# A change to a kernel

A Trainium2 kernel in Tile. Each change is traced through the code before it is run; then its result is given, and at the end why.

## The inputs

From the reference program:

~~~python
D_MODEL = 1024
BATCH = 1
SEQ = 512
DEPTH = 1
DEC_BATCH = 8
DEC_SEQ = 1
PAST_LEN = 256
PAGE_SIZE = 128
HEAD_DIM = 64
DN_HEADS = 8
NSA_HEADS = 8
NSA_KV_HEADS = 2
NSA_GROUP = NSA_HEADS // NSA_KV_HEADS
DN_WIDTH = DN_HEADS * HEAD_DIM
NSA_WIDTH = NSA_HEADS * HEAD_DIM
MIX_WIDTH = DN_WIDTH + NSA_WIDTH
CONV_WIDTH = 4
DN_CONV_DIM = 3 * DN_WIDTH
DN_CHUNK = 64
CMP_BLOCK = 64
SEL_BLOCK = 64
TOP_N = 16
N_LOCAL_BLOCKS = 2
WINDOW = 512
CMP_HIDDEN = 128
Q_BLOCK = 128
NSA_KV_KINDS = 6
MEM_LEN = 256
MEM_HEADS = 4
MEM_HEAD_DIM = D_MODEL // MEM_HEADS
D_FF = 4 * D_MODEL
RMS_EPS = 1e-6
FORCE_SCORE = 1e3
NEG_INF = -1e30
ATTN_SCALE = HEAD_DIM ** -0.5
OFF_DN_QKV = 0
OFF_DN_Z = OFF_DN_QKV + DN_CONV_DIM
OFF_DN_B = OFF_DN_Z + DN_WIDTH
OFF_DN_A = OFF_DN_B + DN_HEADS
OFF_NSA_Q = OFF_DN_A + DN_HEADS
OFF_NSA_KV = OFF_NSA_Q + NSA_WIDTH
OFF_NSA_G = OFF_NSA_KV + NSA_KV_KINDS * NSA_KV_HEADS * HEAD_DIM
IN_COLS = OFF_NSA_G + 3 * NSA_HEADS
~~~

The reference program's inputs, by name, type and shape:

~~~text
x_prompt: float32 [1, 512, 1024]
x_sample: float32 [8, 1, 1024]
mem_prompt: float32 [1, 256, 1024]
cache_nsa_kv: float32 [1, 20, 128, 4, 2, 64]
cache_win_kv: float32 [1, 8, 256, 2, 2, 64]
cache_mem_kv: float32 [1, 8, 256, 2, 4, 256]
state_dn_conv: float32 [1, 8, 3, 1536]
state_dn_rec: float32 [1, 8, 8, 64, 64]
page_table: int32 [8, 2]
ln_mix: float32 [1, 1024]
w_in: float32 [1, 1024, 3368]
dn_conv_w: float32 [1, 4, 1536]
dn_a_log: float32 [1, 8]
dn_dt_bias: float32 [1, 8]
dn_norm: float32 [1, 64]
cmp_pe: float32 [1, 2, 64, 64]
cmp_w1: float32 [1, 2, 4096, 128]
cmp_b1: float32 [1, 2, 128]
cmp_w2: float32 [1, 2, 128, 64]
w_out: float32 [1, 1024, 1024]
ln_mem: float32 [1, 1024]
ln_memkv: float32 [1, 1024]
w_mem_q: float32 [1, 1024, 1024]
w_mem_kv: float32 [1, 1024, 2048]
w_mem_o: float32 [1, 1024, 1024]
ln_ffn: float32 [1, 1024]
w_up: float32 [1, 1024, 4096]
w_down: float32 [1, 4096, 1024]
ln_final: float32 [1024]
~~~

## The kernel

This version passes the check below. Parts that the changes do not touch are left out, as marked.

~~~python
from contextlib import ExitStack
import numpy as np
import concourse.bass as bass
from concourse import mybir
F32 = mybir.dt.float32
F32R = mybir.dt.float32r
BF16 = mybir.dt.bfloat16
I32 = mybir.dt.int32
AF = mybir.ActivationFunctionType
ALU = mybir.AluOpType
AX = mybir.AxisListType
TILE = dict(schedule_with_timeline_sim=True)
# ... lines 13 to 47 left out
def win_columns():
    q0, k0, v0, z0, kv0 = 0, 512, 1024, 1536, 2576
    tiles = []
# ... lines 51 to 64 left out
def layout(i):
# ... lines 66 to 68 left out
    def panels(w):
# ... lines 70 to 72 left out
    xp, xs = a["x_prompt"][0], a["x_sample"][:, 0]
    o["xa"] = fm(xp[:256])
    o["xb"] = fm(np.concatenate([xp[256:], xs], 0))
    o["xm"] = fm(a["mem_prompt"][0])
    w = a["w_in"][0]
    o["w_in"] = np.stack([panels(w[:, c])[0, 0] for _, c in win_columns()])
    o["w_bag"] = w[:, bag_columns()].reshape(8, 128, 40).transpose(1, 0, 2)
    wo = a["w_out"][0]
    rows = list(range(512))
    for h in nsa_heads():
        rows += dims(512 + 64 * h, 64)
    o["w_out"] = panels(wo[rows])[0]
    o["w_mq"] = panels(a["w_mem_q"][0])[0]
    o["w_mo"] = panels(a["w_mem_o"][0])[0]
    o["w_mk"] = panels(a["w_mem_kv"][0][:, :1024])[0]
    o["w_mv"] = a["w_mem_kv"][0][:, 1024:].reshape(4, 2, 128, 2, 512).transpose(3, 0, 2, 1, 4)
    o["w_up"] = panels(a["w_up"][0])[0]
    o["w_dn"] = panels(a["w_down"][0])
# ... lines 91 to 94 left out
    al = np.tile(a["dn_a_log"][0][None, :], (128, 4))
    dt = np.tile(a["dn_dt_bias"][0][None, :], (128, 4))
    o["small"] = np.concatenate(
        g + [a["cmp_b1"][0].T, np.concatenate([dnn, dnn])[:, None], cw, cs, al, dt], 1)
# ... lines 99 to 102 left out
    npg = pages.shape[0]
# ... lines 104 to 106 left out
    o["pages"] = np.concatenate([cmp_, skt, sv], 1)
    o["page_table"] = np.tile(a["page_table"].reshape(1, 16), (128, 1))
    win = a["cache_win_kv"][0]
    o["wkt"] = win[:, :, 0].transpose(2, 3, 0, 1).reshape(128, 8, 256)
    o["wv"] = win[:, :, 1].reshape(8, 2, 128, 128).transpose(2, 0, 1, 3)
# ... lines 112 to 116 left out
    return {k: np.ascontiguousarray(v) for k, v in o.items()}
# ... lines 118 to 122 left out
def unlayout(r):
    y = np.concatenate([r["ya"], r["yb"]], 2).transpose(2, 1, 0).reshape(520, 1024)
    kv = r["kvp"].reshape(6, 2, 64, 520).transpose(3, 0, 1, 2)
    win_s = np.concatenate([r["win_s"].reshape(8, 255, 2, 2, 64), kv[512:, 4:][:, None]], 1)[None]
# ... lines 127 to 131 left out
    out = (
        y[:512].reshape(1, 512, 1024), y[512:].reshape(8, 1, 1024),
        kv[:512, :4].reshape(1, 1, 512, 4, 2, 64), kv[:512, 4:].reshape(1, 1, 512, 2, 2, 64),
        np.concatenate([mk, mv], 1).reshape(1, 1, 256, 2, 4, 256),
        cv[:3].reshape(1, 1, 3, 1536), rp,
        kv[512:, :4].reshape(1, 8, 1, 4, 2, 64), win_s,
        np.concatenate([cs, cv[3:].reshape(8, 1, 1536)], 1).reshape(1, 8, 3, 1536),
        r["rec_s"].transpose(2, 1, 0, 3).reshape(1, 8, 8, 64, 64),
    )
    return tuple(np.ascontiguousarray(x) for x in out)
class Build:
    def __init__(self, tc, I, O, dbg=None):
        self.tc, self.nc, self.I, self.O, self.dbg = tc, tc.nc, I, O, dbg
# ... lines 145 to 148 left out
    def mm(self, out, lhsT, rhs, start=True, stop=True):
        self.nc.tensor.matmul(out, lhsT, rhs, start=start, stop=stop, skip_group_check=True)
    def copy(self, out, in_):
        self.flip ^= 1
        if self.flip:
            self.nc.scalar.copy(out, in_)
        else:
            self.nc.vector.tensor_copy(out, in_)
    def transpose(self, out, in_):
        k = in_.shape[0]
        self.nc.tensor.transpose(out, in_, self.ident[:k, :k])
    def psum(self, tag):
        t = self.ps.tile([128, 512], F32, tag=tag, name=f"ps_{tag}", bufs=1 if tag in "om" else 2)
        return t
    def split(self, hi, lo, x):
        self.nc.scalar.copy(hi, x)
        self.nc.vector.tensor_tensor(lo, x, hi.bitcast(F32), op=ALU.subtract)
    def panel(self, src):
# ... lines 167 to 174 stand in the diff
    def mm3(self, out, ahi, alo, bhi, blo, start, stop):
        self.mm(out, ahi, bhi, start=start, stop=False)
        self.mm(out, ahi, blo, start=False, stop=False)
        self.mm(out, alo, bhi, start=False, stop=stop)
    def gemm(self, w, x, n, k0=8):
        hi, lo = w
        ps = self.psum("g")
        m = hi.shape[2]
# ... lines 183 to 189 stand in the diff
        ws = [(j, self.panel(panels[j])) for j in js]
        for h in range(2):
            for j, w in ws:
                done(j, h, self.gemm(w, xs[h], HN[h]))
    def ssq(self, acc, c, x, n, eng=None):
        nc = self.nc
        eng = eng or nc.gpsimd
        if c == 0:
            nc.scalar.activation(acc[:, :n], x, AF.Square)
# ... lines 199 to 201 left out
        eng.tensor_tensor(acc[:, :n], acc[:, :n], sq[:, :n], op=ALU.add)
    def rstd(self, acc, n, tag="t"):
        nc = self.nc
        ps = self.psum(tag)
        self.mm(ps[:, :n], self.ones[:], acc[:, :n])
# ... lines 207 to 210 left out
    def normed(self, x, n, r, gain, hi, lo):
        nc = self.nc
        for c in range(8):
            y = self.tp.tile([128, 264], F32, tag="xn", name="xn", bufs=3)
# ... lines 215 to 217 left out
            self.split(hi[:, c, :], lo[:, c, :], y[:, :n])
# ... lines 219 to 222 left out
    def run(self):
        tc, nc, I = self.tc, self.nc, self.I
        with ExitStack() as es:
            pool = lambda **k: es.enter_context(tc.tile_pool(**k))
            self.cp = pool(name="cp", bufs=1)
            self.xp = pool(name="xp", bufs=1)
            self.xnp = pool(name="xnp", bufs=1)
            self.wp = pool(name="wp", bufs=3)
            self.tp = pool(name="tp", bufs=2)
            self.ps = pool(name="ps", bufs=2, space=bass.MemoryType.PSUM)
            self.dp = pool(name="dp", bufs=1, space=bass.MemoryType.DRAM)
            self.setup()
            self.mixers()
            self.rest()
    def setup(self):
        nc, I, cp = self.nc, self.I, self.cp
# ... lines 239 to 241 left out
        for c in range(0, 8, 2):
            nc.sync.dma_start(self.xh[0][:, c:c + 2, :], I["xa"][:, c:c + 2, :])
        small = self.small = cp.tile([128, S_COLS], F32, name="small")
        nc.sync.dma_start(small[:], I["small"])
        for c in range(0, 8, 4):
            nc.sync.dma_start(self.xh[1][:, c:c + 4, :], I["xb"][:, c:c + 4, :])
        cst = self.cst = cp.tile([128, C_COLS], F32, name="cst")
        nc.sync.dma_start(cst[:], I["consts"])
# ... lines 250 to 259 left out
        self.xn = []
        for h in range(2):
            n = HN[h]
            acc = self.tp.tile([128, 264], F32, tag="ssq", name="ssq")
            for c in range(8):
                self.ssq(acc, c, self.xh[h][:, c, :], n, nc.vector)
            r = self.rstd(acc, n)
            hl = self.xhl(h)
            self.normed(self.xh[h], n, r, 0, *hl)
            self.xn.append(hl)
    def mixers(self):
        tc, nc, I, O = self.tc, self.nc, self.I, self.O
        with ExitStack() as es:
# ... lines 273 to 276 left out
            tiles = win_columns()
            names = [n for n, _ in tiles]
            panels = [I["w_in"][j] for j in range(len(tiles))]
            self.alloc_dn()
            self.zs = self.mp.tile([128, 4, 8], F32, name="zs")
            self.nq = self.mp.tile([128, 4, 520], F32, name="nq")
            self.nk = {b: self.mp.tile([128, 520], F32, name=f"nk{b}") for b in ("s", "w")}
            self.nv = {b: self.mp.tile([128, 4, 128], F32, name=f"nv{b}") for b in ("s", "w")}
            self.vnew = {b: self.mp.tile([8, 128], F32, name=f"vn{b}") for b in ("s", "w")}
            def done(j, h, ps):
                n = names[j]
                if n == "bag":
                    self.bag(h, ps)
                elif n in ("ck", "cv"):
                    self.cmp_tile("ck cv".split().index(n), h, ps)
                elif n[0] in "kqv" and n[1].isdigit():
                    self.dn_tile(n[0], int(n[1]), h, ps)
                elif n[0] == "z":
                    self.z_tile(int(n[1]), h, ps)
                elif n[:2] == "nq":
                    r = int(n[2])
                    t0 = 256 * h
                    nc.scalar.activation(self.nq[:, r, t0:t0 + HN[h]], ps, AF.Copy, scale=0.125)
                else:
                    self.kv_tile(n, h, ps)
            names.append("bag")
            panels.append(I["w_bag"])
            def run(*tiles):
                self.gemm_group(panels, [names.index(t) for t in tiles], self.xn, done)
            run("bag", "k0", "k1")
            self.dn_decay()
            run("ck", "cv")
            run("k2", "k3")
            self.cmp_hidden(0)
            self.cmp_blocks(1)
            run("q0", "q1")
            run("q2", "q3")
# ... lines 314 to 316 left out
            run("v0", "v1")
            run("v2", "v3")
            run("sk", "wk")
            run("sv", "wv")
            self.dn_samples()
            run("nq0", "nq1")
# ... lines 323 to 336 stand in the diff
        pg = mp.tile([128, 16], I32, name="pg")
        nc.sync.dma_start(pg[:], I["page_table"])
        self.idx = mp.tile([128, 16], I32, name="idx")
        nc.vector.tensor_scalar(self.idx[:], pg[:], 128.0, self.cst[:, C_PP:C_PP + 1], op0=ALU.mult, op1=ALU.add)
        self.w2 = mp.tile([128, 2, 64], F32, name="w2")
        nc.sync.dma_start(self.w2[:], I["w2"])
    def gather(self, out, k, off):
        self.nc.gpsimd.indirect_dma_start(
            out=out, out_offset=None, in_=self.I["pages"],
            in_offset=bass.IndirectOffsetOnAxis(ap=self.idx[:, k:k + 1], axis=0), element_offset=off)
    def cmp_tile(self, kind, h, ps):
        t0 = 256 * h
        if h == 0:
            self.kvt = getattr(self, "kvt", {})
            self.kvt[kind] = self.ap.tile([128, 520], F32, tag="kv", name="kv")
        self.copy(self.kvt[kind][:, t0:t0 + HN[h]], ps)
# ... lines 353 to 356 left out
    def cmp_blocks(self, kind):
        nc = self.nc
        kv = self.kvt[kind]
        G = self.G = self.xp.tile([128, 81, 32], F32, tag="x", name="G")
        src = kv[:, 0:512].rearrange("p (b k r) -> p b k r", b=8, r=2)
        for g in range(2):
            for par in range(2):
                self.copy(G[64 * par:64 * par + 64, 8 * g:8 * g + 8, :], src[64 * g:64 * g + 64, :, :, par])
        nc.gpsimd.dma_start(G[:, 16, :], self.I["pe"][kind])
        for k in range(16):
            self.gather(G[:, 17 + 4 * k:21 + 4 * k, :].rearrange("p a b -> p (a b)"), k, 128 * kind)
    def cmp_hidden(self, kind):
        nc, mp, ap, G = self.nc, self.mp, self.ap, self.G
        ps1 = self.psum("m")
        for q in range(4):
            w = self.wp.tile([128, 8, 128], F32, tag="raw", name="w1", bufs=2)
            nc.sync.dma_start(w[:], self.I["w1"][kind, q])
# ... lines 374 to 382 left out
        if kind == 0:
# ... lines 384 to 388 left out
            for g in range(2):
                p = slice(64 * g, 64 * g + 64)
# ... lines 391 to 405 left out
    def kv_tile(self, n, h, ps):
        nc, ap = self.nc, self.ap
        t0 = 256 * h
        br = n[0]
        kind = {"sk": 2, "sv": 3, "wk": 4, "wv": 5}[n]
        if n[1] == "k":
            dst = self.nk[br]
        else:
            if h == 0:
                self.kvt[kind] = ap.tile([128, 520], F32, tag="kv", name="kv")
            dst = self.kvt[kind]
        self.copy(dst[:, t0:t0 + HN[h]], ps)
# ... lines 418 to 420 left out
        if n[1] == "v":
# ... lines 422 to 424 left out
            self.copy(self.nv[br][:].rearrange("p c f -> p (c f)"), pt[:])
# ... lines 426 to 445 left out
    def bag(self, h, ps):
        nc, mp, sm = self.nc, self.mp, self.small
        if h == 0:
            self.bt = self.ap.tile([128, 520], F32, tag="pre", name="bt", bufs=3)[0:40]
# ... lines 450 to 477 left out
        self.be = mp.tile([128, 2, 32], F32, name="be")
# ... lines 479 to 488 left out
    def alloc_dn(self):
        mp = self.mp
        self.qk = [mp.tile([128, 2, 2, 512], F32, tag=f"qk{i}", name=f"qk{i}") for i in range(2)]
        self.vt = mp.tile([128, 4, 512], F32, name="vt")
        self.kt = mp.tile([128, 4, 512], F32, name="kt")
        self.P = mp.tile([128, 4, 8, 128], F32, name="P")
# ... lines 495 to 500 left out
    def dn_tile(self, kind, j, h, ps):
        nc, ap, sm = self.nc, self.ap, self.small
        ct = {"q": 0, "k": 4, "v": 8}[kind] + j
        if h == 0:
            self.pre = getattr(self, "pre", {})
            pre = self.pre[ct] = ap.tile([128, 515], F32, tag="pre", name="pre", bufs=3)
# ... lines 507 to 509 left out
        pre = self.pre.pop(ct)
# ... lines 511 to 513 left out
        acc = ap.tile([128, 512], F32, tag="acc", name="acc")
# ... lines 515 to 522 left out
        if kind == "v":
            src = acc[:]
        else:
# ... lines 526 to 530 left out
            src = []
# ... lines 532 to 553 left out
                G = ap.tile([128, 4, 128], F32, tag="DT", name="GT")
# ... lines 555 to 560 left out
    def dn_mats(self):
        nc, ap, P = self.nc, self.ap, self.P
        self.aqd = self.dp.tile([4, 128, 8, 128], F32, name="aqd")
        for c in range(4):
            AQ = ap.tile([128, 8, 128], F32, tag=("nb", "Xs")[c % 2], name="AQ", bufs=1)
            qT, kT = (self.qk[c // 2][:, c % 2, i, :] for i in range(2))
            for g in range(2):
                for e in range(2):
# ... lines 569 to 574 left out
                    hs = slice(4 * g + e, 4 * g + 4, 2)
                    nc.vector.tensor_tensor(AQ[:, hs, :], pk[:, 256:512].rearrange("p (a i) -> p a i", a=2), P[:, c, hs, :], op=ALU.mult)
                    for a in range(2):
                        h = 4 * g + 2 * a + e
                        nc.vector.scalar_tensor_tensor(P[:, c, h, :], pk[:, 128 * a:128 * a + 128], self.sg[:, c, h:h + 1],
                                                       P[:, c, h, :], op0=ALU.mult, op1=ALU.mult)
            nc.gpsimd.dma_start(self.aqd[c], AQ[:])
    def dn_solve(self):
        nc, ap = self.nc, self.ap
        P = self.P[:].rearrange("p c h i -> p (c h) i")
        nb = ap.tile([128, 32, 32], F32, tag="nb", name="nb", bufs=1)
        X = ap.tile([128, 32, 32], F32, tag="Xs", name="Xs", bufs=1)
        blk = [slice(32 * b, 32 * b + 32) for b in range(4)]
        for s in blk:
            nc.vector.transpose(nb[s], P[s, :, s].rearrange("p c i -> p i c"))
# ... lines 590 to 592 left out
        for j in range(31):
# ... lines 594 to 596 left out
            nc.gpsimd.tensor_tensor(tv, nb[:, j + 1:32, j].unsqueeze(2).to_broadcast([128, n, m]),
                                    X[:, j, 0:m].unsqueeze(1).to_broadcast([128, n, m]), op=ALU.mult)
            nc.gpsimd.tensor_tensor(X[:, j + 1:32, 0:m], X[:, j + 1:32, 0:m], tv, op=ALU.subtract)
        for s in blk:
            nc.vector.transpose(P[s, :, s].rearrange("p c i -> p i c"), X[s])
        self.X = X
    def dn_double(self):
        nc, ap, X = self.nc, self.ap, self.X
        P = self.P[:].rearrange("p c h i -> p (c h) i")
        blk = [slice(32 * b, 32 * b + 32) for b in range(4)]
        XB = ap.tile([128, 32, 32], F32, tag="nb", name="XB", bufs=1)
        for s in blk[:3]:
            nc.vector.transpose(XB[s].rearrange("p c j -> p j c"), X[s].rearrange("p i j -> p j i"))
        Y = ap.tile([64, 32, 32], F32, tag="Xs", name="Y", bufs=1)
        nc.scalar.copy(Y[0:32], XB[0:32])
        for k0 in (0, 16):
            for lo in (0, 64):
                pt, pu = self.psum("s"), self.psum("t")
                p, u = (t[:].rearrange("p (c i) -> p c i", c=16) for t in (pt, pu))
                ts = ap.tile([128, 16, 32], F32, tag="acc", name="ts")
                a, b = slice(lo, lo + 32), slice(lo + 32, lo + 64)
                for k in range(16):
                    self.mm(p[b, k, :], P[a, k0 + k, b], XB[a, k0 + k, :])
                self.copy(ts[b], p[b])
                for k in range(16):
                    self.mm(u[a, k, :], ts[b, k, :], P[b, k0 + k, b])
                    if lo == 0:
                        self.mm(u[b, k, :], P[b, k0 + k, b], ts[b, k, :])
                nc.vector.tensor_scalar(P[a, k0:k0 + 16, b], u[a], -1.0, None, op0=ALU.mult)
                if lo == 0:
                    nc.vector.tensor_scalar(Y[b, k0:k0 + 16, :], u[b], -1.0, None, op0=ALU.mult)
        for k1 in (0, 8, 16, 24):
            pt, pu = self.psum("s"), self.psum("t")
            p, u = (t[:].rearrange("p (c i) -> p c i", c=8) for t in (pt, pu))
            ts = ap.tile([128, 8, 64], F32, tag="acc", name="ts2")
            for k in range(8):
                self.mm(p[64:128, k, 0:32], P[0:64, k1 + k, 64:128], Y[0:64, k1 + k, :])
            for k in range(8):
                self.mm(p[64:128, k, 32:64], P[32:64, k1 + k, 64:128], XB[32:64, k1 + k, :])
            self.copy(ts[64:128], p[64:128])
            for k in range(8):
                self.mm(u[0:64, k, :], ts[64:128, k, :], P[64:128, k1 + k, 64:128])
            nc.vector.tensor_scalar(P[0:64, k1:k1 + 8, 64:128], u[0:64], -1.0, None, op0=ALU.mult)
    def head_norm(self, o, P, H, out):
        nc, ap = self.nc, self.ap
        q = ap.tile([128, 512], F32, tag="sgm", name="hq")
        qv = q[:P, 0:64 * H].rearrange("p (h d) -> p h d", h=H)
        m = ap.tile([128, 8], F32, tag="hm", name="hm", bufs=2)
        nc.gpsimd.tensor_tensor(qv, o, o, op=ALU.mult)
        nc.vector.tensor_reduce(m[:P, 0:H], qv, axis=AX.X, op=ALU.add)
        nc.scalar.activation(m[:P, 0:H], m[:P, 0:H], AF.Ln, bias=self.eps[:P, 0:1], scale=1.0 / 64)
        nc.scalar.activation(m[:P, 0:H], m[:P, 0:H], AF.Exp, scale=-0.5)
        nc.vector.tensor_tensor(out, o, m[:P, 0:H].unsqueeze(2).to_broadcast([P, H, 64]), op=ALU.mult)
    def dn_chain(self):
        nc, ap, mp = self.nc, self.ap, self.mp
# ... lines 652 to 656 left out
        def state(c):
            rr = self.vt[:, c, :]
            if c:
                qT, kT = (self.qk[c // 2][:, c % 2, i, :] for i in range(2))
                pk, pq = self.psum("s"), self.psum("t")
                for ps, x in ((pk, kT), (pq, qT)):
                    for p in range(4):
                        self.mm(ps[:, 128 * p:128 * p + 128], x[:, 128 * p:128 * p + 128], S[:, p, :])
                r = ap.tile([128, 512], F32, tag="pre", name="cr", bufs=3)
# ... lines 666 to 671 stand in the diff
                    nc.gpsimd.tensor_tensor(sv, sv, self.ex[r0, 2, c, e:8:2].unsqueeze(2).to_broadcast([64, 4, 64]), op=ALU.mult)
            pv = self.psum("s")
            for h in range(8):
# ... lines 675 to 680 stand in the diff
                self.mm(pu[p0:p0 + 64, 64 * (h // 2):64 * (h // 2) + 64], self.kt[:, c, 64 * h:64 * h + 64], v[:, 64 * h:64 * h + 64])
            for e in range(2):
                r0 = slice(64 * e, 64 * e + 64)
                sv = S[r0, :, 64 * e:64 * e + 64]
                uv = pu[r0, 0:256].rearrange("p (a d) -> p a d", a=4)
                if c:
                    nc.vector.tensor_tensor(sv, sv, uv, op=ALU.add)
                else:
                    nc.vector.tensor_copy(sv, uv)
            if c:
                q = qe[c] = ap.tile([128, 512], F32, tag="pre", name="cq", bufs=3)
                nc.vector.tensor_tensor(h8(q[:]), h8(pq[:]), bc(self.ex[:, 0, c, :]), op=ALU.mult)
        def output(c):
            AQ = ap.tile([128, 8, 128], F32, tag=("nb", "Xs")[c % 2], name="cAQ", bufs=1)
            nc.sync.dma_start(AQ[:], self.aqd[c])
            po = self.psum("o")
            for h in range(8):
                self.mm(po[:, 64 * h:64 * h + 64], AQ[:, h, :], vn[c][:, 64 * h:64 * h + 64])
            o = ap.tile([128, 512], F32, tag="sgm", name="co")
            if c:
                nc.vector.tensor_tensor(o[:], po[:], qe[c][:], op=ALU.add)
            else:
                nc.scalar.copy(o[:], po[:])
            self.head_norm(h8(o[:]), 128, 8, h8(o[:]))
            pt = self.psum("t")
# ... lines 706 to 732 stand in the diff
        o = self.kt[:, 2 * h:2 * h + 2, 128 * j:128 * j + 128]
        nc.gpsimd.tensor_tensor(o, o, s[:, 0:256].rearrange("p (c t) -> p c t", c=2), op=ALU.mult)
        if h:
            nc.vector.tensor_copy(self.zs[:, j, :], s[:, 256:264])
    def dn_samples(self):
        nc, ap, mp, sm = self.nc, self.ap, self.mp, self.small
        st = sm[:, S_CS:S_CS + 288].rearrange("p (c j b) -> p c j b", j=3, b=8)
        w = sm[:, S_CW:S_CW + 48].rearrange("p (c j) -> p c j", j=4)
        nc.sync.dma_start(self.O["cs_o"], st[:, :, 1:3, :])
        nc.gpsimd.dma_start(self.O["cv_o"], self.cv[:])
        a = mp.tile([128, 12, 8], F32, name="sa")
# ... lines 744 to 771 left out
    def dn_state(self):
        nc, ap, mp = self.nc, self.ap, self.mp
        q, k, v, kb, dec = self.sample
        nc.sync.dma_start(self.vt[:], self.I["rec"].rearrange("p c b v -> p c (b v)"))
        po = mp.tile([128, 32], F32, name="so")
        i64 = self.cst[:, C_I64:C_I64 + 64].unsqueeze(1).to_broadcast([128, 8, 64])
        for c in range(4):
            R = self.vt[:, c, :].rearrange("p (b v) -> p b v", b=8)
            b8 = slice(8 * c, 8 * c + 8)
            bc = lambda x: x[:, b8].unsqueeze(2).to_broadcast([128, 8, 64])
            t1 = ap.tile([128, 8, 64], F32, tag="DT", name="st1")
            t2 = ap.tile([128, 8, 64], F32, tag="DT", name="st2")
            nc.gpsimd.tensor_tensor(t1[:], R, bc(kb), op=ALU.mult)
            nc.vector.tensor_tensor(t2[:], i64, bc(v), op=ALU.mult)
            nc.vector.tensor_tensor(t1[:], t1[:], t2[:], op=ALU.add)
# ... lines 787 to 789 left out
            nc.vector.tensor_tensor(t2[:], ps[:].rearrange("p (b v) -> p b v", b=8), bc(k), op=ALU.mult)
            nc.vector.tensor_tensor(R, R, t2[:], op=ALU.add)
            ps = self.psum("m")
            for b in range(8):
                for e in range(2):
                    r = slice(64 * e, 64 * e + 64)
                    self.mm(ps[r, b:b + 1], R[r, b, :], q[r, 8 * c + b:8 * c + b + 1])
            nc.vector.tensor_copy(po[:, b8], ps[:, 0:8])
        nc.gpsimd.dma_start(self.O["rec_s"].rearrange("p c b v -> p c (b v)"), self.vt[:])
        t = mp.tile([128, 32], F32, name="sot")
        nc.vector.tensor_tensor(t[:], po[:], po[:], op=ALU.mult)
        ps = self.psum("m")
# ... lines 802 to 804 left out
        nc.vector.tensor_tensor(po[:], po[:], t[:], op=ALU.mult)
        self.osm = mp.tile([128, 4, 8], F32, name="osm")
        nc.vector.scalar_tensor_tensor(self.osm[:].rearrange("p c b -> p (c b)"), po[:], self.small[:, S_DNN:S_DNN + 1],
                                       self.zs[:].rearrange("p c b -> p (c b)"), op0=ALU.mult, op1=ALU.mult)
    def nsa_cmp_prompt(self):
        nc, ap, mp = self.nc, self.ap, self.mp
        ps = self.psum("m")
        for qi in range(4):
            for r in range(4):
                self.mm(ps[:, 64 * qi + 16 * r:64 * qi + 16 * r + 16], self.nq[:, r, 128 * qi:128 * qi + 128], self.kcz[:])
# ... lines 815 to 822 left out
        nc.vector.tensor_tensor(sv, sv, mb, op=ALU.subtract)
# ... lines 824 to 829 left out
        nc.vector.tensor_tensor(sv, sv, mb, op=ALU.mult)
        pt = self.psum("m")
        for qi in range(4):
# ... lines 833 to 839 stand in the diff
        kp = {}
        kpt = self.xp.tile([128, 2, 2, 2, 512], F32R, tag="x", name="kp")
        for x, br in enumerate("sw"):
            for g in range(2):
                t = kp[br, g] = kpt[:, x, g]
                src = self.nk[br][64 * g:64 * g + 64, 0:512]
                for rows in (lo_, up_):
                    nc.scalar.copy(t[rows, 0, :], src)
                for rows in (lo_, up_):
                    nc.vector.tensor_tensor(t[rows, 1, :], src, t[64 * g:64 * g + 64, 0, :].bitcast(F32), op=ALU.subtract)
        for r in range(4):
            qp = []
            for g in range(2):
                t = ap.tile([128, 512], F32R, tag=("pre", "acc")[g], name=f"qp{g}", bufs=3 - g)
                rows, oth = (lo_, up_) if g == 0 else (up_, lo_)
                src = self.nq[rows, r, 0:512]
                nc.scalar.copy(t[rows], src)
                nc.vector.tensor_tensor(t[oth], src, t[rows].bitcast(F32), op=ALU.subtract)
                qp.append(t)
            po = self.psum("o")
            for g in range(2):
                self.mm(po[64 * g:64 * g + 64, :], self.vcz[:, 2 * r + g, :], self.pc[:], True, False)
            for x, br in enumerate("sw"):
# ... lines 863 to 873 stand in the diff
                        self.mm(s[:, n - 128:n], self.idb[:], self.caub[:], False, True)
                        m = ap.tile([128, 2], F32, tag="am", name="am", bufs=4)
                        nc.vector.tensor_reduce(m[:, 0:1], s[:, 0:n], axis=AX.X, op=ALU.max, negate=True)
                        nc.scalar.activation(p[:, 0:n], s[:, 0:n], AF.Exp, bias=m[:, 0:1], accum_out=m[:, 1:2])
                        nc.vector.reciprocal(m[:, 1:2], m[:, 1:2])
                        gate = self.sg[:, qi, 16 + 3 * h + 1 + x:16 + 3 * h + 2 + x]
                        nc.vector.tensor_scalar(p[:, 0:n], p[:, 0:n], m[:, 1:2], gate, op0=ALU.mult, op1=ALU.mult)
                        pt = self.psum("t")
                        for j in range(qi + 1):
                            self.transpose(pt[:, 128 * j:128 * j + 128], p[:, 128 * j:128 * j + 128])
                        nc.scalar.copy(t[:, 0:n], pt[:, 0:n])
# ... lines 885 to 895 stand in the diff
            k = self.vt[:].rearrange("p c (b t) -> p c b t", b=2)
            v = [ap.tile([128, 4, 2, 128], F32, tag=("nb", "Xs")[i], name=f"vv{br}", bufs=1) for i in range(2)]
            if br == "w":
                nc.gpsimd.dma_start(k, self.I["wkt"].rearrange("p (c b) t -> p c b t", b=2))
                for i in range(2):
                    nc.gpsimd.dma_start(v[i][:], self.I["wv"][:, 4 * i:4 * i + 4])
            else:
                for b in range(8):
                    for p in range(2):
                        self.gather(k[:, b // 2, b % 2, 128 * p:128 * p + 128], 2 * b + p, 256)
                for b in range(8):
                    for p in range(2):
                        self.gather(v[b // 4][:, b % 4, p, :], 2 * b + p, 384)
            return k, v
        nc.sync.dma_start(self.O["win_s"], self.I["win"][:, 1:256, :])
# ... lines 911 to 915 left out
        for g in range(2):
            rows = slice(64 * g, 64 * g + 64)
            src = self.nq[rows, :, 512:520].rearrange("p r b -> p b r")
            nc.vector.tensor_copy(qa[rows, :, g:8:2], src)
            for b in range(8):
                nc.vector.tensor_copy(qz[rows, b, 8 * b + g:8 * b + 8:2], self.nq[rows, :, 512 + b])
# ... lines 922 to 933 left out
        po = self.psum("m")
# ... lines 935 to 937 left out
        nc.vector.tensor_tensor(e[:], s[0:64, 0:32], self.cst[0:64, C_XC:C_XC + 32], op=ALU.add)
        softmax(e[:], 0)
        pt = self.psum("t")
        self.transpose(pt[0:32, 0:64], e[:])
        nc.vector.tensor_copy(cm[:], pt[0:32, 0:64])
        self.mm(po[:, 0:64], self.vcs[:], cm[:], True, False)
        loaded = load("s")
        yield
        for x, br in enumerate("sw"):
            kt, vv = loaded
            s = self.psum("s")
            for b in range(8):
                self.mm(s[0:64, 0:256], qz[:, b, :], kt[:, b // 2, b % 2, :], b == 0, b == 7)
            self.mm(s[0:64, 256:264], qaf, self.nk[br][:, 512:520])
            e = ap.tile([64, 264], F32, tag="sgm", name="ns")
            nc.scalar.copy(e[:, 0:256], s[0:64, 0:256])
# ... lines 954 to 960 left out
            nc.vector.tensor_copy(new[:], pt[0:8, 128:192])
            self.mm(po[:, 0:64], self.vnew[br][:], new[:], False, False)
            for b in range(8):
                for p in range(2):
                    self.mm(po[:, 8 * b:8 * b + 8], vv[b // 4][:, b % 4, p, :], big[:, p, 8 * b:8 * b + 8], False, x + p == 2)
# ... lines 966 to 976 stand in the diff
        self.ssq(acc, c, xh[:, c, :], HN[h])
    def rest(self):
        tc, nc, I, O = self.tc, self.nc, self.I, self.O
        X = self.xp.tile([128, 8, 520], F32, tag="x", name="x2")
        self.xh = [X[:, :, 0:256], X[:, :, 256:520]]
        nc.sync.dma_start(self.xh[0], I["xa"])
        nc.sync.dma_start(self.xh[1], I["xb"])
        with ExitStack() as es:
# ... lines 985 to 987 left out
            accs = [self.tp.tile([128, 264], F32, tag="ssq", name="ssq") for _ in range(2)]
            self.gemm_pairs([I["w_out"][j] for j in range(8)], self.xs,
                            lambda j, h, ps: self.residual(self.xh[h], accs[h], j, h, ps))
            xs = self.next_norm(accs, 2)
# ... lines 992 to 995 left out
            self.gemm_pairs([I["w_mq"][j] for j in range(8)], xs, put)
            xs = [self.xhl(h) for h in range(2)]
            self.mem_samples(xs)
            accs = [self.tp.tile([128, 264], F32, tag="ssq", name="ssq") for _ in range(2)]
            self.gemm_pairs([I["w_mo"][j] for j in range(8)], xs,
                            lambda j, h, ps: self.residual(self.xh[h], accs[h], j, h, ps))
            xs = self.next_norm(accs, 3)
        with ExitStack() as es:
            pool = lambda **k: es.enter_context(tc.tile_pool(**k))
            self.ap = pool(name="ap3", bufs=2, reuse_waits="tile")
            for q in range(4):
                hs = [(self.ap.tile([128, 8, HN[h]], F32R, tag=f"hh{h}", name=f"hh{h}"),
                       self.ap.tile([128, 8, HN[h]], F32R, tag=f"hl{h}", name=f"hl{h}")) for h in range(2)]
                def up(j, h, ps):
# ... lines 1010 to 1014 left out
                    self.split(hs[h][0][:, j, :], hs[h][1][:, j, :], s[:, :n])
                self.gemm_pairs([I["w_up"][8 * q + j] for j in range(8)], xs, up)
                if q < 3:
                    dn = lambda j, h, ps: nc.vector.tensor_tensor(self.xh[h][:, j, :], self.xh[h][:, j, :], ps, op=ALU.add)
                else:
                    accs = [self.tp.tile([128, 264], F32, tag="ssq", name="ssq") for _ in range(2)]
                    dn = lambda j, h, ps: self.residual(self.xh[h], accs[h], j, h, ps)
                self.gemm_pairs([I["w_dn"][q, j] for j in range(8)], hs, dn)
            for h in range(2):
                n = HN[h]
                r = self.rstd(accs[h], n)
                for c in range(8):
                    y = self.tp.tile([128, 264], F32, tag="xn", name="y", bufs=3)
# ... lines 1028 to 1030 left out
    def next_norm(self, accs, gain):
        out = []
        for h in range(2):
# ... lines 1034 to 1036 left out
            out.append(hl)
        return out
    def mem_kv(self):
        nc, ap, mp, I = self.nc, self.ap, self.mp, self.I
        xm = [self.wp.tile([128, 4, 256], F32, tag="raw", name="xm", bufs=2) for i in range(2)]
        acc = self.tp.tile([128, 264], F32, tag="ssq", name="ssqm")
        for i in range(2):
            nc.sync.dma_start(xm[i][:], I["xm"][:, 4 * i:4 * i + 4])
        for c in range(8):
            self.ssq(acc, c, xm[c // 4][:, c % 4, :], 256)
        r = self.rstd(acc, 256, "g")
        hi, lo = (mp.tile([128, 8, 256], F32R, tag=f"qk{i}", name=f"xm{i}") for i in range(2))
        self.normed(xm, 256, r, 1, hi, lo)
        self.mkd = self.dp.tile([128, 8, 256], F32, name="mkd")
        self.mvd = self.dp.tile([256, 1024], F32, name="mvd")
        for j in range(8):
            ps = self.gemm(self.panel(I["w_mk"][j]), (hi, lo), 256)
            t = ap.tile([128, 256], F32, tag="kv", name="mkt")
            self.copy(t[:], ps)
            nc.gpsimd.dma_start(self.mkd[:, j, :], t[:])
        for p in range(2):
            pv = [self.psum("g"), self.psum("g")]
            for k4 in range(4):
                whi, wlo = self.panel(I["w_mv"][p, k4])
                for m in range(2):
                    ms = slice(128 * m, 128 * m + 128)
                    for k in range(2):
                        kk = 2 * k4 + k
                        self.mm3(pv[m][:], hi[:, kk, ms], lo[:, kk, ms], whi[:, k, :], wlo[:, k, :], kk == 0, kk == 7)
            for m in range(2):
                fs = slice(512 * p, 512 * p + 512)
                t = ap.tile([128, 512], F32, tag="kv", name="mvt")
# ... lines 1069 to 1078 left out
    def mem_head(self, xs, h):
# ... lines 1080 to 1088 left out
        for h2 in range(2):
# ... lines 1090 to 1098 left out
                m = ap.tile([128, 2], F32, tag="mm", name="mmx", bufs=4)
# ... lines 1100 to 1107 left out
            for d in range(2):
                fs = slice(128 * d, 128 * d + 128)
                po = self.psum("om"[d])
# ... lines 1111 to 1113 left out
    def mem_samples(self, xs):
        nc, ap, mp = self.nc, self.ap, self.mp
# ... lines 1116 to 1146 left out
        for b4 in range(2):
            self.mem_head(xs, 1 + b4)
            po = [self.psum("g"), self.psum("g")]
# ... lines 1150 to 1164 left out
def kernel(**inputs):
# ... lines 1166 to 1170 left out
    I = {n: nc.dram_tensor(f"in_{n}", a.shape, mybir.dt.from_np(a.dtype), kind="ExternalInput").ap() for n, a in arrays.items()}
    O = {n: nc.dram_tensor(f"out_{n}", s, F32, kind="ExternalOutput").ap() for n, s in OUTS.items()}
# ... lines 1173 to 1176 left out
~~~

## The check

Each version is built for the chip and then run in the instruction-level simulator with its race detector on. The run must end, and the outputs must be finite and agree with the reference within bounds. A version can fail by a data race, a semaphore race, a deadlock, NaN or inf, wrong values, a read of memory that it has not written, or a refusal by the build. The simulator fills memory that was never written with NaN and refuses most reads of bytes that still belong to an earlier tile. Tile gives a tile its slot at its first write; tiles of one tag take their slots in the order in which the code first writes them, while other ready work may be reordered; a deadlock over slots is found when the kernel is built. The race detector takes semaphore waits and drains, with what follows from them, as order. Queue order serves between TensorE's matmuls and transposes, except in the row-tile case below; on another engine it does not order a compute instruction's write after an earlier compute instruction's read, whatever the distance. It also counts as data races, when nothing orders them, two engines on one PSUM bank and 32-partition quadrant, reads included; two matmuls from different row tiles of one tiling mode into one bank and quadrant; and two Pool instructions in which different Q7 cores both read or both write the same 16 partitions, the cores being counted from each operand's start partition. A wait on an engine's compute instruction covers its earlier compute instructions. Most reads of SBUF or PSUM bytes last written under another tensor's name are refused, padding included.

## Change 1, to the kernel above

~~~diff
--- before.py
+++ after.py
@@ -167,8 +167,8 @@
         n = src.shape[-1]
         shape = [128, 8, n] if n <= 128 else [128, 2, n]
         raw = self.wp.tile(shape, F32, tag="raw", name="wraw", bufs=2)
-        hi = self.wp.tile(shape, F32R, tag="whi", name="whi")
-        lo = self.wp.tile(shape, F32R, tag="wlo", name="wlo")
+        hi = self.wp.tile(shape, F32R, tag="whi", name="whi", bufs=2)
+        lo = self.wp.tile(shape, F32R, tag="wlo", name="wlo", bufs=2)
         self.nc.sync.dma_start(raw[:], src)
         self.split(hi[:], lo[:], raw[:])
         return hi, lo
@@ -183,7 +183,7 @@
         for k in range(8):
             self.mm3(ps[:m, :n], hi[:, k, :], lo[:, k, :], x[0][:, k, :], x[1][:, k, :], k == 0, k == 7)
         return ps[:m, :n]
-    def gemm_pairs(self, panels, xs, done, group=2):
+    def gemm_pairs(self, panels, xs, done, group=1):
         for i in range(0, len(panels), group):
             self.gemm_group(panels, range(i, min(i + group, len(panels))), xs, done)
     def gemm_group(self, panels, js, xs, done):
@@ -323,14 +323,21 @@
             run("nq2", "nq3")
             self.dn_double()
             self.nsa_cmp_prompt()
-            self.dn_chain()
-            run("z0", "z1")
+            chain, nsa = self.dn_chain(), self.nsa_prompt()
+            for i, _ in enumerate(chain):
+                next(nsa)
+                if i == 4:
+                    run("z0", "z1")
             run("z2", "z3")
             self.dn_state()
+            samples = self.nsa_samples()
+            for i, _ in enumerate(nsa):
+                if i % 8 == 7:
+                    next(samples, None)
+            for _ in samples:
+                pass
             self.xs = [self.xhl(h) for h in range(2)]
-            samples = self.nsa_samples()
-            self.nsa_prompt(lambda r: r and next(samples))
-            self.dn_out()
+            self.mixed()
             self.mem_kv()
     def load_pages(self):
         nc, I, mp = self.nc, self.I, self.mp
@@ -666,6 +673,7 @@
                 nc.vector.tensor_tensor(h8(r[:]), h8(pk[:]), bc(self.ex[:, 0, c, :]), op=ALU.mult)
                 nc.vector.tensor_tensor(r[:], rr, r[:], op=ALU.subtract)
                 rr = r[:]
+                yield
                 for e in range(2):
                     r0 = slice(64 * e, 64 * e + 64)
                     sv = S[r0, :, 64 * e:64 * e + 64]
@@ -675,6 +683,7 @@
                 self.mm(pv[:, 64 * h:64 * h + 64], self.P[:, c, h, :], rr[:, 64 * h:64 * h + 64])
             v = vn[c] = ap.tile([128, 512], F32, tag="acc", name="cvn")
             nc.vector.tensor_tensor(h8(v[:]), h8(pv[:]), bc(self.sg[:, c, 0:8]), op=ALU.mult)
+            yield
             pu = self.psum("m")
             for h in range(8):
                 p0 = 64 * (h % 2)
@@ -706,27 +715,32 @@
             for p in range(4):
                 self.transpose(pt[:, 128 * p:128 * p + 128], o[:, 128 * p:128 * p + 128])
             nc.scalar.activation(self.kt[:, c, :], pt[:], AF.Copy, scale=self.small[:, S_DNN:S_DNN + 1])
-        state(0)
+        yield from state(0)
         for c in range(1, 4):
-            state(c)
+            yield from state(c)
             output(c - 1)
+            yield
         output(3)
         for e in range(2):
             r0 = slice(64 * e, 64 * e + 64)
             nc.gpsimd.dma_start(self.O["rec_p"][r0], S[r0, :, 64 * e:64 * e + 64])
-    def dn_out(self):
-        for c in range(4):
-            hi, lo = self.xs[c // 2]
-            t = slice(128 * (c % 2), 128 * (c % 2) + 128)
-            if c == 3:
+    def mixed(self):
+        for h in range(2):
+            hi, lo = self.xs[h]
+            for j in range(4):
+                self.split(hi[:, 4 + j, 0:256], lo[:, 4 + j, 0:256], self.nq[:, j, 256 * h:256 * h + 256])
+            for c in (2 * h, 2 * h + 1):
+                t = slice(128 * (c % 2), 128 * (c % 2) + 128)
+                self.split(hi[:, 0:4, t], lo[:, 0:4, t], self.kt[:, c, :].rearrange("p (a t) -> p a t", a=4))
+            if h:
                 self.split(hi[:, 0:4, 256:264], lo[:, 0:4, 256:264], self.osm[:])
-            self.split(hi[:, 0:4, t], lo[:, 0:4, t], self.kt[:, c, :].rearrange("p (a t) -> p a t", a=4))
+                self.split(hi[:, 4:8, 256:264], lo[:, 4:8, 256:264], self.nqs[:])
     def z_tile(self, j, h, ps):
         nc = self.nc
         n = HN[h]
         if h == 0:
-            self.zt = self.ap.tile([128, 520], F32, tag=("kv", "DT")[j // 2], name="zt")
-        s = self.zt[:, 256 * h:256 * h + n]
+            self.pre["z", j] = self.ap.tile([128, 520], F32, tag=("kv", "DT")[j // 2], name="zt")
+        s = self.pre["z", j][:, 256 * h:256 * h + n]
         nc.vector.tensor_scalar(s, ps, -43.0, None, op0=ALU.max)
         self.silu_gate(s, None)
         nc.vector.tensor_tensor(s, ps, s, op=ALU.mult)
@@ -833,7 +847,7 @@
             self.transpose(pt[0:64, 128 * qi:128 * qi + 128], s[:, qi].rearrange("p h n -> p (h n)"))
         self.pc = mp.tile([64, 512], F32, name="pc")
         self.copy(self.pc[:], pt[0:64, :])
-    def nsa_prompt(self, then):
+    def nsa_prompt(self):
         nc, ap, mp = self.nc, self.ap, self.mp
         lo_ = slice(0, 64)
         up_ = slice(64, 128)
@@ -863,11 +877,12 @@
                 for qi in range(4):
                     q = slice(128 * qi, 128 * qi + 128)
                     n = 128 * (qi + 1)
-                    i = (qi + x) % 2
-                    p2, t2 = (self.P[:, 2 * i + k].rearrange("p (g a) t -> p g (a t)", g=2) for k in range(2))
+                    ts = []
                     for g in range(2):
                         h = 2 * r + g
-                        p, t = p2[:, g, :], t2[:, g, :]
+                        p = ap.tile([128, 512], F32, tag="np", name="np")
+                        t = ap.tile([128, 512], F32, tag="nt", name="nt")
+                        ts.append(t)
                         s = self.psum("s")
                         self.mm(s[:, 0:n], qp[g][:, q], kp[br, g][:, 0, 0:n], True, False)
                         self.mm(s[:, 0:n], qp[g][:, q], kp[br, g][:, 1, 0:n], False, False)
@@ -885,11 +900,10 @@
                     for j in range(qi + 1):
                         for g in range(2):
                             rows = slice(64 * g, 64 * g + 64)
-                            self.mm(po[rows, q], self.nv[br][:, j, rows], t2[:, g, 128 * j:128 * j + 128], False, x == 1 and j == qi)
-            for h in range(2):
-                hi, lo = self.xs[h]
-                self.split(hi[:, 4 + r, 0:256], lo[:, 4 + r, 0:256], po[:, 256 * h:256 * h + 256])
-            then(r)
+                            self.mm(po[rows, q], self.nv[br][:, j, rows], ts[g][:, 128 * j:128 * j + 128], False, x == 1 and j == qi)
+                    yield
+            nc.scalar.copy(self.nq[:, r, 0:512], po[:])
+            yield
     def nsa_samples(self):
         nc, ap, mp = self.nc, self.ap, self.mp
         def load(br):
@@ -966,11 +980,10 @@
             if x == 0:
                 loaded = load("w")
                 yield
-        pv = po[:, 0:64].rearrange("p (b r g) -> p r g b", b=8, r=4)
-        hi, lo = self.xs[1]
+        self.nqs = mp.tile([128, 4, 8], F32, name="nqs")
         for g in range(2):
             rows = slice(64 * g, 64 * g + 64)
-            self.split(hi[rows, 4:8, 256:264], lo[rows, 4:8, 256:264], pv[rows, :, g, :])
+            nc.vector.tensor_copy(self.nqs[rows], po[rows, 0:64].rearrange("p (b r g) -> p r g b", b=8, r=4)[:, :, g, :])
         yield
     def residual(self, xh, acc, c, h, ps):
         self.nc.vector.tensor_tensor(xh[:, c, :], xh[:, c, :], ps, op=ALU.add)
~~~

### Trace

1. The hunks, in order.
- `panel`: tags `whi` and `wlo` go from the pool's `bufs=3` to `bufs=2`.
- `gemm_pairs`: the default `group` goes from 2 to 1.
- `mixers`: `dn_chain` and `nsa_prompt` become generators and are interleaved. `run("z0", "z1")` moves to `i == 4`. `nsa_samples` is stepped every eighth `nsa` step. `self.xs` is allocated after both. `mixed` replaces `dn_out`.
- `state`: two `yield`s, after `rr = r[:]` (tag `pre`) and after `v` (tag `acc`).
- Chain driver: `yield from state(c)`, and a `yield` after `output(c - 1)`.
- `mixed`: splits `nq`, `kt`, `osm` and `nqs` into `xs`.
- `z_tile`: `zt` is kept per `j` in `self.pre`.
- `nsa_prompt`: `p` and `t` leave `self.P` for new tags `np` and `nt`. `po` (PSUM tag `o`) is copied into `nq[:, r, 0:512]`. It yields after each `qi` and each `r`.
- `nsa_samples`: new tile `nqs`, written from `po` (tag `m`).

2. Do two slots of `whi`/`wlo` suffice? `gemm_group` builds `ws = [(j, self.panel(panels[j])) for j in js]` and keeps all of them live over both `h`. The largest call, `run("bag", "k0", "k1")`, holds three `whi` and three `wlo` tiles. The matmul order is (bag,0), (k0,0), (k1,0), (bag,1), (k0,1), (k1,1). The third panel's `split` needs a slot, and bag's slot frees only after gemm (bag,1).

3. Can gemm (bag,1) run ahead of (k1,0)? Each gemm takes `self.psum("g")`, and `"g" in "om"` is false, so the tag has two slots. The `g` tiles are first written in code order: tile 3 is (k1,0) and tile 4 is (bag,1). Tile 4 cannot be first written before tile 3. Tile 3's matmuls read `hi` of k1, which waits for a `whi` slot. Bag's slot needs tile 4's matmuls, and k0's slot needs tile 5's (k0,1). Both come after tile 3. The cycle is: `whi` tile 3 waits on the release of `whi` tile 1, which waits on `g` tile 4, which waits on `g` tile 3, which waits on `whi` tile 3. The `group=1` hunk does not help, because `run` calls `gemm_group` directly. Bag's panel has shape [128, 8, 40] but still takes one whole slot of the tag. This is a slot deadlock on every schedule.

4. The chain's yields, counted by hand. `state(0)` has `c` = 0 and skips the first yield, so i=0 is its yield after `v`. Then i=1, 2 are in `state(1)`, and i=3 follows `output(0)`. Likewise i=4, 5, 6 cover `state(2)` and `output(1)`, and i=7, 8, 9 cover `state(3)` and `output(2)`. That gives ten calls of `next(nsa)`. `nsa_prompt` yields 2×4+1 = 9 times per `r`, 36 in all, so no `StopIteration` is raised. Steps i=0 to 7 are the `qi` steps of r=0, i=8 copies `po`, and i=9 opens r=1.

5. Does PSUM tag `o` survive the interleave? It has `bufs=1`. At i=0 `nsa_prompt` writes `po = self.psum("o")` with the `vcz` matmuls. Its last reader, `nc.scalar.copy(self.nq[:, r, 0:512], po[:])`, is traced at i=8. `output(0)`, traced before i=3, takes another `o` tile and must wait for that release.

The release needs all eight `qi` steps of r=0, whose `s` tiles (two slots) are first written in code order among the chain's. The order of `s` tiles runs on through `state(2)`'s `pk` and `pv`, and through `state(3)`'s `pv`, which is traced before i=8 and after the last `qi` step at i=7. `state(2)`'s `pv` precedes the `qi` steps at i=5 to 7, and it is freed by the write of `v = vn[2]` in tag `acc`.

6. Tag `acc` in that window. `qp1` is declared with `bufs=3 - g` = 2, and the passing `ts` tiles use the pool default, whose declaration is left out. The write order is `vn[0]`, `qp1` (i=0), `vn[1]`, `vn[2]`. `vn[0]` is read by `pu` and by `output(0)`. `qp1` is read by every `qi` step of r=0. With two slots, `vn[1]` needs one of them freed.
- `vn[0]` frees after `output(0)`, which waits on tag `o`, and so on the end of r=0.
- `qp1` frees after the step at i=7.
- `state(1)`'s `pv` holds one `s` slot until `vn[1]` is written, so the remaining `s` tiles rotate through the other slot.
- `state(2)`'s `pk` reads `S`, which is updated from `pu`, which reads `vn[1]`. That `pk` precedes the `s` tiles of steps i=4 to 7.

So `vn[1]` waits on `qp1`, which waits on step 7's `s`, which waits on `pk(2)`, which waits on `vn[1]`. With two `acc` slots this is a second slot cycle, traced later than the one in step 3.

7. `z_tile` at i=4. `o = self.kt[:, 2*h:2*h+2, ...]` is multiplied in place by the gate. At i=4 only `output(0)` has written the normed result into `kt[:, 0]`. Chunks 1 to 3 for `j` = 0, 1 still hold keys, of which `pu` of `state(2)` and `state(3)` reads those of chunks 2 and 3 afterwards, and `output` later overwrites them ungated. The values would be wrong, but only a kernel that builds reaches this.

8. `nq` reuse. The copy of `po` into `nq[:, r, 0:512]` follows the `qp` reads of the same `r` and leaves columns 512:520 for the samples. Tile tracks both accesses on one tile, so this closes.

9. `samples`. After the chain 26 `nsa` steps remain, giving `next(samples, None)` at i=7, 15 and 23. The third of these calls writes `nqs` on both halves, before `mixed` reads it. The write is a VectorE fp32 read of PSUM into SBUF, which is legal. `self.xs` is now allocated after its last former user in `nsa_samples` is gone.

10. `np` and `nt`. Both `ts` tiles stay live until the `po` matmuls, which fits two slots. They add 2 tags × 2 × 2 KiB = 8 KiB per partition. The `whi`/`wlo` cut returns 2 × 4 KiB, and `nqs` adds 128 bytes. The total cannot be formed from the printed lines, since the pool declarations are left out.

11. Weighing. The cycle of step 3 rests on printed lines only: three live panels, two slots, and the write order of tag `g`. It is certain and is found when the kernel is built. The cycle of step 6 is of the same kind. The wrong values of step 7 lie behind the build. A space refusal is possible but not shown, as the growth is nearly balanced. The forecast is a deadlock over slots at build, first at `run("bag", "k0", "k1")`.

Verdict before the run: it deadlocks (chance of passing: 2 in 100).

### Result

The version deadlocked.

~~~text
DeadlockException: Deadlock detected!
Tile wraw_588 (needed by I-591, InstDMACopy from kernel.py::172) is waiting for a slot of tag 'raw' of pool 'wp' (bufs=2); all of that tag's slots are held by wraw_258, wraw_582.
Tile whi_259 (needed by I-262, InstTensorCopy from kernel.py::164) is waiting for a slot of tag 'whi' (without tag= or offset=, a tile's tag is its name) of pool 'wp' (bufs=2); all of that tag's slots are held by whi_247, whi_253.
Tile pre_793 (needed by I-794, InstMemset from kernel.py::514) is waiting for a slot of tag 'pre' (without tag= or offset=, a tile's tag is its name) of pool 'ap' (bufs=3); all of that tag's slots are held by bt_289, pre_316, pre_344.
If the tiles on a line above must be live at the same time, raise bufs= for their tag or give some of them another tag.
  line 1186, in kernel: with tile.TileContext(nc, **TILE) as tc:
~~~

## Trying a fix

Step 3 found it: `whi_259` is the third panel of `run("bag", "k0", "k1")`; `whi_247` and `whi_253` hold both slots. `wraw_588` and `pre_793` queue behind it. Splitting the call keeps `bufs=2`. Steps 5, 6 and 7 name the faults behind it: tag `o` and early gating.

~~~diff
--- before.py
+++ after.py
@@ -304,5 +304,6 @@
             def run(*tiles):
                 self.gemm_group(panels, [names.index(t) for t in tiles], self.xn, done)
-            run("bag", "k0", "k1")
+            run("bag")
+            run("k0", "k1")
             self.dn_decay()
             run("ck", "cv")
@@ -325,8 +326,7 @@
             self.nsa_cmp_prompt()
             chain, nsa = self.dn_chain(), self.nsa_prompt()
-            for i, _ in enumerate(chain):
+            for _ in chain:
                 next(nsa)
-                if i == 4:
-                    run("z0", "z1")
+            run("z0", "z1")
             run("z2", "z3")
             self.dn_state()
@@ -703,5 +703,5 @@
             AQ = ap.tile([128, 8, 128], F32, tag=("nb", "Xs")[c % 2], name="cAQ", bufs=1)
             nc.sync.dma_start(AQ[:], self.aqd[c])
-            po = self.psum("o")
+            po = self.psum("g")
             for h in range(8):
                 self.mm(po[:, 64 * h:64 * h + 64], AQ[:, h, :], vn[c][:, 64 * h:64 * h + 64])
~~~

No group now holds over two panels. `output` takes `g`, idle during the chain, so `vn[0]` is released without waiting for the end of r=0, and `vn[1]` gets its `acc` slot beside `qp1`; this needs `output(0)` matmuls to run ahead of `vn[1]`. The z gates meet finished outputs. Left-out slot counts and the space total, nearly level but 128 bytes up, remain the risk, which weighs less than the three cures. Chance of passing: 72 in 100.

The patched version passed the check.

The run confirms that the three edits together build and give right values; the patched version was not run on a chip. The patch cures the slot cycle of tag `whi` and keeps `bufs=2` and the interleave. It gives up running `z0` and `z1` inside the chain. The `g` and gate hunks were not tested alone. The forecast's `acc` account takes two slots, as `bufs=3 - g` gives for `qp1`. `run` still bypasses `group=1`.

## Why change 1 failed

Two rules of Tile decide it. The check states the first, that tiles of one tag are first written in the order of the code. The second is that a slot frees only after the last access to its tile. Lowering the default of `gemm_pairs` could not shorten a group that `run` hands straight to `gemm_group`. Before the change both tags took the `bufs=3` of `wp`, which gave each of the three panels a slot.

On a chip. The build stops while the instructions are being ordered, so no program exists and nothing reaches a chip.

The trace in hindsight. Steps 2 and 3 decided it, and they hold: three live panels against two `whi` slots.

Step 10 rested on declarations that are left out; step 6 had `bufs=3 - g` for `acc`. Step 11 called the cycle of step 6 of the same kind as that of step 3.

Step 5 followed only the `s` tiles and missed a cycle that does close on printed lines. The transposes of `output(0)` first write a tile of tag `t` before the `t` tiles of the step at i=3, and they need the `o` tile of `output(0)`. That tile waits for the end of r=0, which needs the `t` tiles of the steps at i=3 to 7. In the patched version `output` no longer waits on tag `o`, so this cycle is gone as well. The space doubt is settled as far as the patched version goes: it built with `np`, `nt` and `nqs` in place.

The faults of steps 5 to 7 were not run alone. The patched version has neither in the traced form: `output` takes `self.psum("g")` in place of `"o"`, and `run("z0", "z1")` follows the whole chain, so the gate meets finished outputs in `kt`.

To carry over. When a change lowers `bufs` on a tag, count the tiles of that tag that must be live together at every call site, including callers that bypass the wrapper whose group size was lowered with it.
